# A change to a kernel

A Trainium2 kernel in raw Bass. Each change is traced through the code before it is run; then its result is given, and at the end why.

## The inputs

From the reference program:

~~~python
D_MODEL = 1024
BATCH = 1
SEQ = 2048
DEPTH = 1
DEC_BATCH = 1
DEC_SEQ = 32
PAST_LEN = 128
CHUNK = 64
EPS = 1e-6
LRU_W = D_MODEL // 2
LRU_HEADS = 8
LRU_HD = LRU_W // LRU_HEADS
CONV_W = 4
LRU_C = 8.0
SSM_W = D_MODEL - LRU_W
SSM_H = 16
SSM_G = SSM_W // SSM_H
SSM_P = 64
MIX_W = LRU_W + SSM_W
IN_W = 2 * LRU_W + SSM_W
D_FF = -(-8 * D_MODEL // (3 * 256)) * 256
kernel_name = "hymba_rglru_s5_streaming_step"
~~~

The reference program's inputs, by name, type and shape:

~~~text
x_prompt: float32 [1, 2048, 1024]
x_sample: float32 [1, 32, 1024]
state_conv: float32 [1, 1, 3, 512]
state_lru: float32 [1, 1, 512]
state_ssm_re: float32 [1, 1, 32, 64]
state_ssm_im: float32 [1, 1, 32, 64]
norm_mix: float32 [1, 1024]
w_in: float32 [1, 1024, 1536]
conv_w: float32 [1, 4, 512]
conv_b: float32 [1, 512]
lru_wa: float32 [1, 8, 64, 64]
lru_ba: float32 [1, 512]
lru_wx: float32 [1, 8, 64, 64]
lru_bx: float32 [1, 512]
lru_lambda: float32 [1, 512]
ssm_lambda_re: float32 [1, 32, 64]
ssm_lambda_im: float32 [1, 32, 64]
ssm_b_re: float32 [1, 32, 64, 16]
ssm_b_im: float32 [1, 32, 64, 16]
ssm_c_re: float32 [1, 32, 16, 64]
ssm_c_im: float32 [1, 32, 16, 64]
ssm_d: float32 [1, 512]
ssm_log_dt: float32 [1, 32]
ssm_w_glu: float32 [1, 512, 512]
ssm_b_glu: float32 [1, 512]
norm_lru_out: float32 [1, 512]
norm_ssm_out: float32 [1, 512]
w_out: float32 [1, 1024, 1024]
norm_ffn: float32 [1, 1024]
w_gate: float32 [1, 1024, 2816]
w_up: float32 [1, 1024, 2816]
w_down: float32 [1, 2816, 1024]
norm_final: float32 [1024]
~~~

## The kernel

This version passes the check below. Parts that the changes do not touch are left out, as marked.

~~~python
import math
from contextlib import ExitStack
import concourse.bass as bass
from concourse import mybir
F32 = mybir.dt.float32
F32R = mybir.dt.float32r
ALU = mybir.AluOpType
ACT = mybir.ActivationFunctionType
P = 128
D = 1024
SEQ, DEC_SEQ = 2048, 32
BLOCKS = 1
# ... lines 13 to 15 left out
NB, T0, T = 5, 416, 416
LAST = NB - 1
# ... lines 18 to 27 left out
KD = D // P
# ... lines 29 to 34 left out
D_FF = 2816
NF = D_FF // P
NPAIR = NF // 2
CONV_W = 4
# ... lines 39 to 48 left out
U = KD * P
RING, LEAD_HI, LEAD_LO = 6, 3, 2
assert TPL + TS == T and TPL % L == 0 and T0 == T and T % L == 0 and GROUPS[-1][-1] == LAST
def width(b):
    return T if b else T0
# ... lines 54 to 58 left out
def here(b):
    return slice(T0 + (b - 1) * T, T0 + b * T) if b else slice(0, T0)
IN_ORDER = [("us", 0), ("us", 1), ("us", 2), ("us", 3), ("xl", 0), ("xl", 1), ("gl", 0), ("gl", 1),
            ("gl", 2), ("gl", 3), ("xl", 2), ("xl", 3)]
MIXER = [(15, ('sq1', 0)), (16, ('sq1', 1)), (18, ('sq1', 2)), (19, ('sq1', 3)), (20, ('s1h', 0)), (21, ('n1', 0)), (21, ('h1', 0)), (23, ('h1', 1)), (23, ('h1', 2)), (23, ('h1', 3)), (25, ('gl', 0)), (25, ('us', 0)), (25, ('us', 1)), (25, ('us', 2)), (25, ('us', 3)), (25, ('zst', 0)), (25, ('zst', 1)), (25, ('zst', 2)), (25, ('zst', 3)), (26, ('xl', 0)), (27, ('cv', 0)), (28, ('xl', 1)), (28, ('cv', 1)), (28, ('zl', 0)), (28, ('zl', 1)), (28, ('zl', 2)), (28, ('zl', 3)), (28, ('gl', 1)), (29, ('ga', 0)), (29, ('ga', 1)), (30, ('bx', 0)), (30, ('bx', 1)), (30, ('la', 0)), (30, ('lb', 0)), (31, ('lc', 0)), (31, ('xl', 2)), (31, ('s5', 0)), (33, ('ld', 0)), (33, ('gl', 2)), (33, ('cv', 2)), (33, ('s5', 1)), (34, ('s5', 2)), (34, ('gl', 3)), (34, ('s5', 3)), (35, ('xl', 3)), (35, ('ld', 1)), (35, ('cv', 3)), (36, ('s5', 4)), (36, ('ga', 2)), (36, ('bx', 2)), (37, ('ga', 3)), (37, ('bx', 3)), (37, ('s5', 5)), (37, ('s5', 6)), (37, ('la', 1)), (37, ('gst', 0)), (38, ('lb', 1)), (38, ('lc', 1)), (38, ('s5', 7)), (39, ('gld', 0)), (41, ('nls', 0)), (41, ('ld', 2)), (41, ('s5', 8)), (42, ('ld', 3)), (42, ('s5', 9)), (43, ('s5', 10)), (43, ('gst', 1)), (43, ('gs', 0)), (43, ('nls', 1)), (44, ('s5', 11)), (44, ('s5', 12)), (45, ('s5', 13)), (46, ('s5', 14)), (47, ('gst', 2)), (47, ('s5', 15)), (47, ('gld', 1)), (48, ('s5', 16)), (49, ('gs', 1)), (49, ('s5', 17)), (49, ('gst', 3)), (50, ('slh', 0)), (50, ('gld', 2)), (50, ('gld', 3)), (51, ('nl', 0)), (51, ('ml', 0)), (51, ('gs', 2)), (52, ('ml', 1)), (53, ('gs', 3)), (54, ('glu', 0)), (54, ('glu', 1)), (55, ('ns', 0)), (57, ('ms', 0)), (57, ('ms', 1)), (58, ('out', 0)), (58, ('out', 1)), (58, ('out', 2)), (58, ('out', 3)), (58, ('out', 4)), (58, ('out', 5)), (58, ('out', 6)), (58, ('out', 7)), (58, ('sq2', 0)), (58, ('s2h', 0)), (59, ('n2', 0)), (61, ('h2', 0)), (63, ('h2', 1)), (64, ('h2', 2)), (65, ('h2', 3))]
TURNING = [(15, ('sq1', 0)), (19, ('sq1', 1)), (19, ('sq1', 2)), (19, ('sq1', 3)), (19, ('s1h', 0)), (21, ('n1', 0)), (21, ('h1', 0)), (23, ('h1', 1)), (23, ('h1', 2)), (23, ('h1', 3)), (23, ('zst', 0)), (24, ('zst', 1)), (25, ('us', 0)), (25, ('us', 1)), (25, ('us', 2)), (25, ('us', 3)), (25, ('gl', 0)), (26, ('xl', 0)), (26, ('cv', 0)), (26, ('xl', 1)), (27, ('zst', 2)), (28, ('ga', 0)), (29, ('zl', 0)), (29, ('cv', 1)), (29, ('gl', 1)), (29, ('ga', 1)), (29, ('zst', 3)), (29, ('s5', 0)), (29, ('bx', 0)), (30, ('la', 0)), (30, ('bx', 1)), (31, ('lb', 0)), (31, ('gl', 2)), (31, ('zl', 1)), (32, ('s5', 1)), (32, ('s5', 2)), (32, ('ld', 0)), (33, ('lc', 0)), (33, ('s5', 3)), (33, ('xl', 2)), (33, ('gl', 3)), (33, ('xl', 3)), (33, ('cv', 2)), (34, ('s5', 4)), (34, ('ld', 1)), (34, ('cv', 3)), (35, ('s5', 5)), (35, ('gst', 0)), (35, ('bx', 2)), (36, ('ga', 2)), (37, ('ga', 3)), (37, ('bx', 3)), (37, ('s5', 6)), (37, ('la', 1)), (38, ('lb', 1)), (39, ('lc', 1)), (39, ('zl', 2)), (39, ('s5', 7)), (40, ('ld', 2)), (40, ('s5', 8)), (41, ('gst', 1)), (41, ('gld', 0)), (41, ('s5', 9)), (43, ('ld', 3)), (43, ('gs', 0)), (43, ('gld', 1)), (44, ('s5', 10)), (44, ('zl', 3)), (44, ('nls', 0)), (45, ('gs', 1)), (45, ('nls', 1)), (45, ('s5', 11)), (46, ('s5', 12)), (47, ('s5', 13)), (47, ('gst', 2)), (48, ('s5', 14)), (49, ('s5', 15)), (50, ('s5', 16)), (50, ('slh', 0)), (51, ('nl', 0)), (51, ('s5', 17)), (51, ('gld', 2)), (51, ('gs', 2)), (51, ('gst', 3)), (52, ('ml', 0)), (52, ('ml', 1)), (52, ('gld', 3)), (53, ('gs', 3)), (54, ('glu', 0)), (54, ('glu', 1)), (55, ('ns', 0)), (56, ('ms', 0)), (57, ('ms', 1)), (58, ('out', 0)), (58, ('out', 1)), (58, ('out', 2)), (58, ('out', 3)), (58, ('out', 4)), (58, ('out', 5)), (58, ('out', 6)), (58, ('out', 7)), (58, ('sq2', 0)), (58, ('s2h', 0)), (59, ('n2', 0)), (61, ('h2', 0)), (63, ('h2', 1)), (63, ('h2', 2)), (65, ('h2', 3))]
THIRD = [(21, ('h1', 0)), (23, ('h1', 1)), (23, ('h1', 2)), (23, ('h1', 3)), (25, ('gl', 0)), (26, ('xl', 0)), (27, ('cv', 0)), (28, ('xl', 1)), (28, ('cv', 1)), (28, ('gl', 1)), (29, ('ga', 0)), (29, ('ga', 1)), (30, ('bx', 0)), (30, ('bx', 1)), (30, ('la', 0)), (30, ('lb', 0)), (31, ('lc', 0)), (31, ('xl', 2)), (33, ('ld', 0)), (33, ('gl', 2)), (33, ('cv', 2)), (34, ('gl', 3)), (35, ('xl', 3)), (35, ('ld', 1)), (35, ('cv', 3)), (36, ('ga', 2)), (36, ('bx', 2)), (37, ('ga', 3)), (37, ('bx', 3)), (37, ('la', 1)), (38, ('lb', 1)), (38, ('lc', 1)), (39, ('gld', 0)), (41, ('nls', 0)), (41, ('ld', 2)), (42, ('ld', 3)), (43, ('gs', 0)), (43, ('nls', 1)), (47, ('gld', 1)), (49, ('gs', 1)), (50, ('slh', 0)), (50, ('gld', 2)), (50, ('gld', 3)), (51, ('nl', 0)), (51, ('ml', 0)), (51, ('gs', 2)), (52, ('ml', 1)), (53, ('gs', 3)), (54, ('glu', 0)), (54, ('glu', 1)), (55, ('ns', 0)), (57, ('ms', 0)), (57, ('ms', 1)), (58, ('out', 0)), (58, ('out', 1)), (58, ('out', 2)), (58, ('out', 3)), (58, ('out', 4)), (58, ('out', 5)), (58, ('out', 6)), (58, ('out', 7)), (58, ('sq2', 0)), (58, ('s2h', 0)), (59, ('n2', 0)), (61, ('h2', 0)), (63, ('h2', 1)), (64, ('h2', 2)), (65, ('h2', 3))]
EARLY_US = [(4, ('xr', 0)), (7, ('e1', 0)), (7, ('sq1', 0)), (9, ('sq1', 1)), (9, ('e1', 1)), (9, ('sq1', 2)), (10, ('sq1', 3)), (11, ('e1', 2)), (11, ('s1h', 0)), (12, ('zst', 0)), (12, ('e1', 3)), (12, ('n1', 0)), (12, ('ue', 0)), (12, ('us', 0)), (12, ('us', 1)), (12, ('us', 2)), (12, ('ue', 1)), (12, ('us', 3)), (13, ('ue', 2)), (13, ('ue', 3)), (15, ('zst', 1)), (17, ('zst', 2)), (20, ('zst', 3))]
SECOND = [(25, ('cv', 0)), (25, ('xc', 0)), (25, ('xc', 1)), (26, ('cv', 1)), (27, ('bx', 0)), (27, ('ga', 0)), (28, ('bx', 1)), (28, ('ga', 1)), (29, ('la', 0)), (31, ('xc', 2)), (32, ('lb', 0)), (33, ('ld', 0)), (33, ('lc', 0)), (34, ('ld', 1)), (34, ('cv', 2)), (35, ('xc', 3)), (36, ('cv', 3)), (37, ('ga', 2)), (38, ('bx', 2)), (38, ('ga', 3)), (38, ('bx', 3)), (38, ('lb', 1)), (38, ('la', 1)), (40, ('lc', 1)), (43, ('nls', 0)), (44, ('ld', 2)), (44, ('gld', 0)), (44, ('gld', 1)), (46, ('ld', 3)), (47, ('gs', 0)), (47, ('gs', 1)), (47, ('gld', 2)), (49, ('gs', 2)), (49, ('nls', 1)), (49, ('slh', 0)), (50, ('gld', 3)), (50, ('nl', 0)), (51, ('gs', 3)), (52, ('ml', 0)), (53, ('glu', 0)), (53, ('ml', 1)), (53, ('glu', 1)), (55, ('ns', 0)), (57, ('ms', 0)), (57, ('ms', 1)), (58, ('out', 0)), (58, ('out', 1)), (58, ('out', 2)), (58, ('out', 3)), (58, ('out', 4)), (58, ('out', 5)), (58, ('out', 6)), (58, ('out', 7)), (58, ('sq2', 0)), (59, ('s2h', 0)), (59, ('n2', 0)), (61, ('h2', 0)), (63, ('h2', 1)), (63, ('h2', 2)), (65, ('h2', 3))]
# ... lines 68 to 73 stand in the diff
        order = []
        for i in range(NF):
            order += [("gate", b, i), ("up", b, i)]
            if i % 2 == 0:
                order += [("dn", b * NPAIR + i // 2 - 1, h) if b or i else None for h in range(2)]
        for place, step in enumerate(order):
            out += [step] if step else []
            if (b, place) == (0, 0):
                out.append(("n2", 0, 0))
            if b:
                out += [(kind, b - 1, j) for at, (kind, j) in LEAVING if at == place]
            if b and b + 1 < NB and place == X_LOAD:
                out.append(("x", b + 1, 0))
            if b + 1 < NB:
# ... lines 88 to 102 stand in the diff
NU = len(SRC)
EARLY = 4
def raw(kind, b, j):
    return kind in ("us", "xl", "gl") and b < 2
SPLIT = {u: i for i, u in enumerate(u for u, s in enumerate(SRC) if not raw(*s))}
OWN = list(SPLIT)[:2 + EARLY]
assert [SRC[u] for u in OWN] == [("glu", 0, 0), ("glu", 0, 1)] + [("out", 0, j) for j in range(EARLY)]
def split_here(u):
    return u < NU and u in SPLIT and u not in OWN
def early(kind, b, j):
    return kind == "out" and b == 0 and j < EARLY
MOVE = STEPS.index(("mv", 0, 0))
# ... lines 115 to 117 left out
for _k, _b, _j in STEPS:
    if _k in ("ck", "bt"):
        PREP[(_k, _j, 0)] = len(PREP)
        PREP[(_k, _j, 1)] = len(PREP)
USE = {}
# ... lines 123 to 129 stand in the diff
        USE[(_k, _b, _j, 1)] = len(USE)
    elif _k == "s5":
# ... lines 132 to 135 left out
PREP_END = max(STEPS.index((k, 0, KL - 1)) for k in ("ck", "bt"))
OPEN_END = STEPS.index(("glu", 0, 0))
# ... lines 138 to 140 left out
for _key in USE:
    _own = {"y5": "s5", "v5": "s5"}.get(_key[0], _key[0])
    _at = STEPS.index(("s5", GROUPS[_key[1]][0], _key[2] + 2 * (_key[0] == "y5")) if _own == "s5" else _key[:3])
# ... lines 144 to 149 left out
    TURN[_key] = TURNS[BANK[_key]]
    TURNS[BANK[_key]] += 1
# ... lines 152 to 158 stand in the diff
    return which != "ns" and sums(which, b) > 0 and b > 0 and (which, b) != ("nf", LAST)
HALVED = {n: i for i, n in enumerate(("n" + k[1:-1], b) for k, b, _ in STEPS if k in HALVES and halved("n" + k[1:-1], b))}
SQ_AT = {n: sum(NCH[w] for w, _ in NORMS[:i]) for i, n in enumerate(NORMS)}
SUM_AT = {n: sum(sums(*w) for w in NORMS[:i]) for i, n in enumerate(NORMS)}
# ... lines 163 to 166 left out
def build(nc, a, outs):
    with ExitStack() as ctx:
        def sem(name):
            return ctx.enter_context(nc.semaphore(name))
# ... lines 171 to 178 left out
        ones = sb("ones", [P, P])
# ... lines 180 to 191 left out
        w_hl = [at(f"w_hl{i}", [P, 2, U], F32R, R0 + i * 8 * U) for i in range(RING)]
# ... lines 193 to 196 left out
        tmp = sb("tmp", [P, 8, T])
        sum_hl = [at(f"sum_hl{i}", [P, T], F32R, YL + 4 * T * (KL + i)) for i in (3, 6)]
        xl = sb("xl", [P, T + 2 * (CONV_W - 1)])
        rstd = sb("rstd", [P, T])
        U5 = top[0]
        u5_wide = [sb(f"u5_wide{i}", [P, GE, W5 - 2]) for i in range(2)]
        rstd2 = at("rstd2", [P, T], F32, U5)
        u5_own = [at(f"u5_own{i}", [P, GE, C5], F32, U5 + 4 * i * GE * C5) for i in range(KL)]
        x_acc, act_hl = [], []
# ... lines 206 to 221 left out
        ff_hl = sb("ff_hl", [P, 3, 2, T], F32R)
# ... lines 223 to 266 left out
        acc = ctx.enter_context(nc.psum_tensor("acc", [P, 8, 512], F32))
        GATE, UP, DN = 0, 1, 2
# ... lines 269 to 274 left out
        G_MIX, G_FFN, G_FIN, G_LRU, G_SSM = 0, 8, 16, 24, 28
        B_A, B_X, B_GLU, CONV, CONVB, LAM = 32, 36, 40, 44, 60, 64
        SGN, HPI, EPSC, CL, NCL, N2CL = 0, 2, 3, 4, 8, 12
        def v1(c):
            return vec[:, c:c + 1]
        def sm(c):
            return small[:, c:c + 1]
        par_a, par_b, par_c, consts = sem("par_a"), sem("par_b"), sem("par_c"), sem("consts")
        dt_done, ang_done, pow_done, pl_done = sem("dt_done"), sem("ang_done"), sem("pow_done"), sem("pl_done")
        c1_done, ck_prod, kj_free, kj_done = sem("c1_done"), sem("ck_prod"), sem("kj_free"), sem("kj_done")
        c1_st = [sem(f"c1_st{i}") for i in range(2)]
        k_st, zero_st, kt_st = [sem(f"k_st{i}") for i in range(2)], sem("zero_st"), sem("kt_st")
        bm_done, btT_done, v_st = sem("bm_done"), sem("btT_done"), [sem(f"v_st{i}") for i in range(KL)]
        bt_prod, rho_done = sem("bt_prod"), sem("rho_done")
        tq_step, tab_done, cos_done, sin_done, trho_done = [sem(n) for n in ("tq_step", "tab_done", "cos_done", "sin_done", "trho_done")]
        t_st, tau_done, bb_done = [[sem(f"t_st{n}{i}") for i in range(4)] for n in range(3)], sem("tau_done"), sem("bb_done")
        x_half = [sem(f"x_half{i}") for i in range(2)]
        x_in = [sem(f"x_in{i}") for i in range(2)]
        w_in = [sem(f"w_in{i}") for i in range(RING)]
        w_hi, w_lo = sem("w_hi"), sem("w_lo")
        m_full, m_free = sem("m_full"), [sem(f"m_free{i}") for i in range(8)]
        gate_full, up_full, dn_full = sem("gate_full"), sem("up_full"), sem("dn_full")
        gate_free, up_free, dn_free = sem("gate_free"), sem("up_free"), sem("dn_free")
        mix_read, gate_act, gate_scaled = sem("mix_read"), sem("gate_act"), sem("gate_scaled")
        early_full, early_free = sem("early_full"), sem("early_free")
        next_in, gelu_done = sem("next_in"), sem("gelu_done")
        xc_done, moved = sem("xc_done"), sem("moved")
        ff_hi, ff_lo = sem("ff_hi"), sem("ff_lo")
        v_step, a_step = sem("v_step"), sem("a_step")
        sq_done, sum_done, rstd_done = sem("sq_done"), sem("sum_done"), sem("rstd_done")
        sum_hi, sum_lo = sem("sum_hi"), sem("sum_lo")
        h_made, h_hi, h_lo = sem("h_made"), sem("h_hi"), sem("h_lo")
        conv_done, bx_done, gates_done, q_done = sem("conv_done"), sem("bx_done"), sem("gates_done"), sem("q_done")
        sqrt_done, ylru_done = sem("sqrt_done"), sem("ylru_done")
        z_st, u_in = [sem(f"z_st{e}") for e in range(KL)], [sem(f"u_in{e}") for e in range(KL)]
        v_in, y_in, t_in = [[sem(f"{n}_in{i}") for i in range(k)] for n, k in (("v", 3), ("y", 3), ("t", 3))]
        t_wide = [sem(f"t_wide{i}") for i in range(WIDE)]
        w_done, p_made, x_made, p_done = sem("w_done"), sem("p_made"), sem("x_made"), sem("p_done")
# ... lines 313 to 318 stand in the diff
            eng.wait_ge(m_full, USE[key] + 1)
            return BANK[key]
        def m_freed(key):
            return m_free[BANK[key]]
        def wait_evacuated(eng, key):
            eng.wait_ge(m_free[BANK[key]], TURN[key] + 1)
# ... lines 325 to 336 left out
        DN_BANK = (DN, DN + 1, DN + 2, GATE, UP, DN, DN + 1, DN + 2)
        DN_GATE, DN_UP = DN_BANK.index(GATE), DN_BANK.index(UP)
        def dn_before(n):
            b, d = n // KD, n % KD
            used = [m for m in range(d) if DN_BANK[m] == DN_BANK[d]]
            if used:
                return b * KD + used[-1] + 1
            return (b - 1) * KD + max(m for m in range(KD) if DN_BANK[m] == DN_BANK[d]) + 1 if b else 0
# ... lines 345 to 376 left out
        def _(sp):
# ... lines 378 to 425 left out
            for step in STEPS:
                kind, b, j = step
                if kind == "x" and b:
                    if b >= 2:
                        sp.wait_ge(y_st[b % 2], 32 * (b // 2))
# ... lines 431 to 435 left out
                elif kind == "xr" and b == AHEAD:
                    sp.wait_ge(up_full, (AHEAD - 2) * NF)
                    sp.dma_start(ahead[:, :, 1, :], a["x"][0][:, :, here(b)]).then_inc(next_in, 16)
                elif kind == "xr":
                    sp.dma_start(rows1[:, :, 0:T], a["x"][0][:, :, here(1)]).then_inc(next_in, 16)
                elif kind == "mv":
                    sp.wait_ge(h_made, 2 * KD)
                    sp.wait_ge(bm_done, KL)
                    sp.wait_ge(ck_prod, 2 * KL)
# ... lines 445 to 461 stand in the diff
                    sp.dma_start(y_dram[:, j * GE:(j + 1) * GE, 0:P], c1t[j % 2][:, :, 1:9, :].rearrange("p g t h -> p g (t h)"))\
                      .then_inc(c1_st[j % 2], 16)
# ... lines 464 to 585 left out
        def _(po):
            po.memset(ones[:], 1.0).then_inc(consts, 1)
            po.memset(small[:, HPI:HPI + 1], math.pi / 2).then_inc(consts, 1)
            po.memset(small[:, EPSC:EPSC + 1], EPS).then_inc(consts, 1)
            po.memset(zero[:], 0.0).then_inc(consts, 1)
            po.wait_ge(consts, 4)
            for q in range(KL):
                po.dma_start(k_dram[:, q * GE:(q + 1) * GE, 0:7 * HG], zero[:]).then_inc(zero_st, 16)
            def sum_up(which, b, m):
                n = SUM_AT[(which, b)]
                po.wait_ge(sq_done, SQ_AT[(which, b)] + m + 1)
                if m == 1:
                    i = NORM_N[(which, b)]
                    if i:
                        k, o = NORMS[i - 1]
                        po.wait_ge(m_full, USE[(k, o, 0)] + 1)
                    if which == "nl":
                        po.wait_ge(ylru_done, KL * (b + 1))
                else:
                    po.wait_ge(sum_done, n + m - 1)
# ... lines 606 to 608 left out
            for kind, b, j in STEPS:
# ... lines 610 to 614 left out
                elif kind == "glu":
                    for m in (2 * j, 2 * j + 1):
                        if 0 < m <= sums("ns", b):
                            sum_up("ns", b, m)
                elif kind == "out" and j >= 2:
                    sum_up("n2", b, j - 1)
                elif kind == "gate" and b == 0:
                    po.wait_ge(gate_act, j + 1)
                    po.tensor_tensor(f_g[:, j % 2, 0:width(0)], f_g[:, j % 2, 0:width(0)], rstd2[:, 0:width(0)], ALU.mult)\
# ... lines 624 to 629 stand in the diff
                elif kind == "s5" and j < GP:
                    gi, t, s = GRP[b], j, j % 2
                    gt, n5, w = gi * GP + j, cols5(gi), cols5(gi) + 2
                    tab, made, turned, states_ = table_of(gt), s5w[w][s], s5p[w], s5x[w][s]
                    po.wait_ge(w_done, gt + 1)
                    if gt >= 2:
                        n = gt - 2
                        po.wait_ge(m_full, USE[("y5", n // GP, n % GP)] + 1)
                    po.tensor_tensor(turned[:, 0], made[:, 0], tab[:, 0], ALU.mult).then_inc(p_made, 1)
                    po.wait_ge(p_made, gt + 1)
# ... lines 640 to 647 left out
                    po.wait_ge(x_made, gt + 1)
                    ends = 1 + (gi == NG - 1)
                    po.tensor_copy(carry5[:, 2 * t:2 * t + 2, 0:ends], states_[:, :, n5:n5 + ends]).then_inc(p_done, 1)
                elif kind == "ck":
                    po.wait_ge(kj_free, 2 * j + 2)
                    po.wait_ge(bb_done, 1)
                    po.tensor_tensor(kj[j % 2][:, :, 0, :], kj[j % 2][:, :, 0, :], dd[:, j * GE:(j + 1) * GE, :], ALU.add)\
                      .then_inc(kj_done, 1)
                elif kind == "tb":
                    def made(ins):
                        made_n[0] += 1
                        ins.then_inc(tq_step, 1)
                        po.wait_ge(tq_step, made_n[0])
                    g = slice(j * GQ, (j + 1) * GQ)
                    if j == 0:
                        po.wait_ge(tau_done, 1)
                        po.wait_ge(par_b, 80)
# ... lines 665 to 684 left out
        def _(act):
# ... lines 686 to 690 left out
            def weight_hi(u):
# ... lines 692 to 697 left out
                act.wait_ge(w_in[u % RING], 16 * (u // RING + 1))
                act.activation(w_hl[u % RING][:, 0, :], w_raw[u % RING][:], ACT.Copy).then_inc(w_hi, 1)
            def square(which, b, k, src):
                n = SUM_AT[(which, b)]
                if not sums(which, b):
                    act.activation(first_sq(b, k), src, ACT.Square).then_inc(sq_done, 1)
# ... lines 704 to 708 left out
                act.activation(tmp[:, 6 + k % 2, 0:width(b)], src, ACT.Square).then_inc(sq_done, 1)
            def root(step):
                act.preload_act_table(ACT.Sqrt)
                bank, tk = wait_m(act, step), width(step[1])
                act.activation(root_of(step), acc[:, bank, 0:tk], ACT.Sqrt, bias=sm(EPSC), scale=1.0 / (NCH[step[0]] * P))\
                   .then_inc(m_freed(step), 1)
            def scaled_silu(j):
                act.wait_ge(gate_free, j + 1)
                act.activation(f_g[:, j % 2, 0:T0], f_g[:, j % 2, 0:T0], ACT.Silu).then_inc(gate_act, 1)
            def hidden_hi(c):
                act.wait_ge(up_free, c + 1)
                if c >= 3:
                    act.wait_ge(dn_full, ((c - 3) // 2 + 1) * KD)
                act.activation(ff_hl[:, c % 3, 0, 0:width(c // NF)], f_g[:, c % 2, 0:width(c // NF)], ACT.Copy).then_inc(ff_hi, 1)
            hidden = []
            for step in STEPS:
                kind, b, j = step
                tk = width(b // NPAIR if kind == "dn" else b)
                if step in PLACE and split_here(PLACE[step] + LEAD_HI):
# ... lines 728 to 734 stand in the diff
                    act.wait_ge(consts, 4)
                    act.activation(pz[:, 0, :], p5[:, 2, :], ACT.Exp).then_inc(dt_done, 1)
                    link(act.activation(pz[:, 16, 0:KL], vec[:, LAM:LAM + KL], ACT.Abs))
                    act.activation(pz[:, 17, 0:KL], pz[:, 16, 0:KL], ACT.Exp, scale=-1.0).then_inc(dt_done, 1)
                elif kind == "pq":
                    act.wait_ge(ang_done, 1)
                    act.activation(rho[0:NP_], pz[0:NP_, 1, 0:GP], ACT.Exp, scale=float(L))
                    act.activation(rho[NP_:P], pz[NP_:P, 1, GP:G], ACT.Exp, scale=float(L)).then_inc(rho_done, 1)
# ... lines 743 to 745 left out
                    act.activation(pt[0][:], pt[1][:], ACT.Sin, bias=sm(HPI), scale=-1.0).then_inc(pow_done, 1)
                elif kind == "ck":
# ... lines 748 to 751 left out
                    for half in range(2):
                        act.wait_ge(ck_prod, 2 * j + half + 1)
                        act.activation(kj[j % 2][:, 4 * half:4 * half + 4].rearrange("p g j h -> p (g j h)"),
                                       acc[0:HG, PREP[("ck", j, half)] % 5, :], ACT.Copy).then_inc(kj_free, 1)
                elif kind == "bt":
                    for half in range(2):
                        act.wait_ge(bt_prod, 2 * j + half + 1)
                        act.activation(btT[j][:, 4 * half:4 * half + 4, :].rearrange("p g c -> p (g c)"),
                                       acc[:, PREP[("bt", j, half)] % 5, :], ACT.Copy).then_inc(btT_done, 1)
                elif kind == "ts":
# ... lines 762 to 766 left out
                    act.activation(q1[:], q2[:], ACT.Sin, bias=sm(HPI), scale=-TWO_PI).then_inc(cos_done, 1)
                    act.wait_ge(cos_done, j + 1)
                    act.activation(q2[:], q0[:], ACT.Sin, scale=TWO_PI)
                    act.activation(q3[:], q0[:], ACT.Sin, scale=-TWO_PI).then_inc(sin_done, 1)
# ... lines 771 to 835 left out
                elif kind == "gg":
                    wait_evacuated(act, ("gl", b, j))
                    row = (kept if b else y_lru)[:, j, 0:tk]
# ... lines 839 to 864 left out
                elif kind == "s5" and j >= 2:
# ... lines 866 to 868 left out
                    act.activation(heads5(gi, o)[:, :, 0:n5], acc[:, bank, 0:2 * n5].rearrange("p (q c) -> p q c", q=2),
                                   ACT.Gelu_apprx_tanh).then_inc(m_freed(("y5", gi, o)), 1)
                elif kind == "gs":
# ... lines 872 to 880 left out
                    act.activation(tokens(act_hl[b % 2][:, KL + j, 0, 0:tk]), natural(zs[:, j]), ACT.Copy).then_inc(g_hi, 1)
                elif kind == "ml":
                    for k in (2 * j, 2 * j + 1):
                        act.wait_ge(nrm, 2 * KL * b + k + 1)
                        act.activation(act_hl[b % 2][:, k, 0, 0:tk], y_lru[:, k, 0:tk], ACT.Copy).then_inc(nrm_hi, 1)
                elif kind == "glu":
                    for g, n in enumerate((2 * j, 2 * j + 1)):
# ... lines 888 to 890 left out
                        act.activation(natural(tmp[:, n % 2, 0:tk].rearrange("p (s c) -> p s c", s=L)),
                                       tokens(acc[:, bank, 0:tk]), ACT.Sigmoid, bias=v1(B_GLU + n))\
                           .then_inc(m_freed((*step, g)), 1)
                    for n in (2 * j, 2 * j + 1):
                        act.wait_ge(yssm_done, b * KL + n + 1)
                        square("ns", b, n, flat(zs[:, n]))
                elif kind == "ms":
                    for k in (2 * j, 2 * j + 1):
                        act.wait_ge(nrm, 2 * KL * b + KL + k + 1)
                        act.activation(tokens(act_hl[b % 2][:, KL + k, 0, 0:tk]), natural(zs[:, k]), ACT.Copy).then_inc(nrm_hi, 1)
                elif kind == "out" and j:
                    wait_row(act, b, j - 1)
                    square("n2", b, j - 1, x_acc[b % 2][:, j - 1, 0:tk])
# ... lines 904 to 909 stand in the diff
                    act.activation(sum_hl[0][:], tmp[:, 2, :], ACT.Copy).then_inc(sum_hi, 1)
                elif kind in ("n1", "nl", "ns", "n2", "nf"):
                    root(step)
                    if step == ("n2", 0, 0):
                        scaled_silu(0)
                elif kind == "gate":
# ... lines 916 to 921 left out
                    if c >= 2:
                        act.wait_ge(ff_lo, c - 1)
                    act.activation(f_g[:, c % 2, 0:tk], acc[:, GATE, 0:tk], ACT.Silu).then_inc(gate_free, 1)
# ... lines 925 to 927 left out
        def _(pe):
            def three(out, w, x, first, last):
                pe.matmul(out, w(0), x(0), start=first, stop=False)
                pe.matmul(out, w(0), x(1), start=False, stop=False)
                return pe.matmul(out, w(1), x(0), start=False, stop=last)
            def m_bank(key):
                if TURN[key]:
                    pe.wait_ge(m_free[BANK[key]], TURN[key])
                elif BANK[key] < SH:
                    pe.wait_ge(kj_free, 2 * KL)
                    pe.wait_ge(btT_done, 2 * KL)
                return BANK[key]
# ... lines 940 to 948 left out
            def product(out, u, c0, x, kn, ready=None):
                slot = w_hl[u % RING]
                for k in range(kn):
                    if ready:
                        ready(k)
                    ins = three(out, lambda s: slot[:, s, c0 + k * P:c0 + (k + 1) * P], lambda s: x(s, k), k == 0, k == kn - 1)
                return ins
            def downs(b, j):
                return max(0, b * NPAIR - 1 + (j + 1) // 2)
            def gates(m):
                return min(2 * m + 3, NB * NF)
            def hidden_x(b):
                return lambda s, k: act_hl[b % 2][:, k, s, 0:width(b)]
            for step in STEPS:
                kind, b, j = step
# ... lines 964 to 969 stand in the diff
                    pe.wait_ge(c1_done, j + 1)
                    for half in range(2):
                        bank = prep_bank(("ck", j, half))
                        for g in range(4 * half, 4 * half + 4):
                            ins = pe.matmul(acc[0:HG, bank, (g % 4) * P:(g % 4 + 1) * P], bb[:, 0, j * GE + g, :],
# ... lines 975 to 984 left out
                elif kind in ("n1", "nl", "ns", "n2", "nf"):
                    if step == ("n1", 0, 0):
                        pe.wait_ge(consts, 4)
                    if not sums(kind, b):
# ... lines 989 to 992 left out
                        ins.then_inc(m_full, 1)
                        continue
                    if halved(kind, b):
# ... lines 996 to 998 left out
                        pe.matmul(acc[:, bank, 0:tk], ones[:].bitcast(F32R), sum_hl[1][:], start=False, stop=True).then_inc(m_full, 1)
# ... lines 1000 to 1002 left out
                    if (kind, b) in URGENT:
                        pe.matmul(acc[:, bank, 0:tk], ones[:], tmp[:, 2, 0:tk], start=True, stop=False)
                        pe.wait_ge(sq_done, SQ_AT[(kind, b)] + NCH[kind])
                        pe.matmul(acc[:, bank, 0:tk], ones[:], tmp[:, 7, 0:tk], start=False, stop=True).then_inc(m_full, 1)
                        continue
                    pe.matmul(acc[:, bank, 0:tk], ones[:], tmp[:, 2, 0:tk], start=True, stop=True).then_inc(m_full, 1)
# ... lines 1009 to 1076 left out
                elif kind == "out":
                    bank = m_bank(step)
                    ready = (lambda k: pe.wait_ge(nrm_lo, 2 * KL * b + k + 1)) if j == 0 else None
                    if (b, j) == (0, KD - 1):
# ... lines 1081 to 1085 left out
                        ins.then_inc(m_full, 1)
                        continue
                    product(acc[:, bank, 0:tk], UNIT[step], 0, hidden_x(b), KD, ready).then_inc(m_full, 1)
                elif kind == "gate":
                    c = chunk(b, j)
                    if c:
                        pe.wait_ge(gate_free, c)
                    else:
                        pe.wait_ge(early_free, EARLY)
                    if downs(b, j):
                        pe.wait_ge(dn_free, (downs(b, j) - 1) * KD + DN_GATE + 1)
                    ready = (lambda k: pe.wait_ge(h_lo, split_at("h2", b) + k + 1)) if j == 0 else None
                    product(acc[:, GATE, 0:tk], UNIT[step], 0, hidden_x(b), KD, ready).then_inc(gate_full, 1)
                elif kind == "up":
                    c = chunk(b, j)
                    if c:
                        pe.wait_ge(up_free, c)
# ... lines 1103 to 1108 stand in the diff
                        pe.wait_ge(ff_lo, 2 * b + 2)
                    for d in range(4 * j, 4 * j + 4):
                        n = b * KD + d
                        if dn_before(n):
                            pe.wait_ge(dn_free, dn_before(n))
                        elif DN_BANK[d] >= EARLY:
                            pe.wait_ge(m_free[DN_BANK[d]], TURNS[DN_BANK[d]])
                        if d == DN_GATE:
                            pe.wait_ge(gate_free, gates(b))
                        elif d == DN_UP:
                            pe.wait_ge(up_free, gates(b))
                        out = acc[:, DN_BANK[d], 0:tk]
                        for q in range(2):
                            slot, c = w_hl[(u + q) % RING], (2 * b + q) % 3
# ... lines 1123 to 1125 left out
        def _(v):
# ... lines 1127 to 1131 left out
            def tt(out, x, y, op):
                return v.tensor_tensor(out, x, y, op)
            def stt(out, x, s, y, op0, op1):
                return v.scalar_tensor_tensor(out=out, in0=x, scalar=s, in1=y, op0=op0, op1=op1)
            MUL, ADD, SUB = ALU.mult, ALU.add, ALU.subtract
# ... lines 1137 to 1231 left out
            def weight_lo(u):
                v.wait_ge(w_hi, SPLIT[u] + 1)
                slot = w_hl[u % RING]
                tt(slot[:, 1, :], w_raw[u % RING][:], slot[:, 0, :].bitcast(F32), SUB).then_inc(w_lo, 1)
            def hidden_lo(c):
                v.wait_ge(ff_hi, c + 1)
                tk = width(c // NF)
                tt(ff_hl[:, c % 3, 1, 0:tk], f_g[:, c % 2, 0:tk], ff_hl[:, c % 3, 0, 0:tk].bitcast(F32), SUB).then_inc(ff_lo, 1)
# ... lines 1240 to 1282 left out
            def states(gi, t):
# ... lines 1284 to 1300 left out
                ins.then_inc(m_freed(key), 1)
# ... lines 1302 to 1310 left out
                link(v.tensor_tensor_scan(made[:, 0].rearrange("p q c -> p (q c)"), tab[:, 2].rearrange("p q c -> p (q c)"),
                                          into[:].rearrange("p q c -> p (q c)"), 0.0, MUL, ADD))
                tt(made[0:NP_, 1], made[NP_:P, 0], tab[NP_:P, 1], MUL)
                tt(made[NP_:P, 1], made[0:NP_, 0], tab[0:NP_, 1], MUL).then_inc(w_done, 1)
            hidden = []
            for step in STEPS:
                kind, b, j = step
                tk = width(b // NPAIR if kind == "dn" else b)
                if step in PLACE and split_here(PLACE[step] + LEAD_LO):
# ... lines 1320 to 1325 stand in the diff
                        if age == 2 or (kind == "dn" and c <= 2 * b + 1):
                            hidden_lo(c)
                    hidden = [(c, age) for c, age in hidden if not (age == 2 or (kind == "dn" and c <= 2 * b + 1))]
# ... lines 1329 to 1356 left out
                elif kind in ("h1", "h2"):
# ... lines 1358 to 1366 left out
                    gain = G_MIX if kind == "h1" else G_FFN
# ... lines 1368 to 1445 left out
                elif kind == "ml":
                    v.wait_ge(rstd_done, NORM_N[("nl", b)] + 1)
                    for k in (2 * j, 2 * j + 1):
                        stt(y_lru[:, k, 0:tk], y_lru[:, k, 0:tk], v1(G_LRU + k), rstd[:, 0:tk], MUL, MUL).then_inc(nrm, 1)
# ... lines 1450 to 1453 left out
                elif kind == "glu":
                    for g, n in enumerate((2 * j, 2 * j + 1)):
                        wait_evacuated(v, (*step, g))
                        tt(flat(zs[:, n]), flat(zs[:, n]), tmp[:, n % 2, 0:tk], MUL).then_inc(yssm_done, 1)
                elif kind == "ms":
                    v.wait_ge(rstd_done, NORM_N[("ns", b)] + 1)
                    for k in (2 * j, 2 * j + 1):
                        stt(flat(zs[:, k]), flat(zs[:, k]), v1(G_SSM + k), rstd[:, 0:tk], MUL, MUL).then_inc(nrm, 1)
# ... lines 1462 to 1466 left out
                elif kind == "out":
# ... lines 1468 to 1471 left out
                    bank, freed = (j, early_free) if early(*step) else (wait_m(v, step), m_freed(step))
                    tt(x_acc[b % 2][:, j, 0:tk], x_acc[b % 2][:, j, 0:tk], acc[:, bank, 0:tk], ADD).then_inc(freed, 1)
                elif kind == "y":
                    v.wait_ge(rstd_done, NORM_N[("nf", b)] + 1)
                    for k in (2 * j, 2 * j + 1):
                        row = x_acc[b % 2][:, k, 0:tk]
                        stt(row, row, v1(G_FIN + k), rstd[:, 0:tk], MUL, MUL).then_inc(y_done, 1)
                elif kind == "gate" and b == 0 and j:
                    scaled_gate(j)
                elif kind == "up":
# ... lines 1482 to 1484 left out
                    else:
                        v.wait_ge(gate_free, c + 1)
# ... lines 1487 to 1492 stand in the diff
                        n = b * KD + d
                        v.wait_ge(dn_full, n + 1)
                        tt(x_acc[o][:, d, 0:tk], x_acc[o][:, d, 0:tk], acc[:, DN_BANK[d], 0:tk], ADD).then_inc(dn_free, 1)
def _layout(inp):
# ... lines 1497 to 1500 left out
    xs = np.zeros((BLOCKS, TB, D), np.float32)
# ... lines 1502 to 1550 left out
def kernel(**inputs):
# ... lines 1552 to 1558 left out
    outs = {k: nc.dram_tensor(f"out_{k}", s, F32, kind="ExternalOutput").ap() for k, s in shapes.items()}
# ... lines 1560 to 1572 left out
~~~

## The check

Each version is built for the chip and then run in the instruction-level simulator with its race detector on. The run must end, and the outputs must be finite and agree with the reference within bounds. A version can fail by a data race, a semaphore race, a deadlock, NaN or inf, wrong values, a read of memory that it has not written, or a refusal by the build. The simulator fills memory that was never written with NaN and refuses most reads of bytes that still belong to an earlier tile.

## Change 1, to the kernel above

~~~diff
--- before.py
+++ after.py
@@ -68,6 +68,9 @@
 LEAVING = [(4, ('nfs', 0)), (4, ('nfs', 1)), (5, ('nfs', 2)), (5, ('nfs', 3)), (8, ('sfh', 0)), (9, ('nf', 0)), (10, ('y', 0)), (10, ('y', 1)), (11, ('yst', 0)), (11, ('y', 2)), (12, ('y', 3)), (12, ('yst', 1))]
 X_LOAD = 14
 FIRST = [('x', 0), ('pa', 0), ('sq1', 0), ('h1', 0), ('sq1', 1), ('xr', 0, 1), ('sq1', 2), ('pq', 0), ('pb', 0), ('sq1', 3), ('h1', 1), ('tb', 0), ('h1', 2), ('n1', 0), ('h1', 3), ('sq1', 0, 1), ('h1', 0, 1), ('tb', 1), ('us', 0), ('us', 1), ('ts', 0), ('sq1', 1, 1), ('ue', 0), ('tr', 0), ('tt', 0), ('pc', 0), ('c1', 0), ('h1', 1, 1), ('ue', 1), ('us', 2), ('us', 3), ('ck', 0), ('zst', 0), ('ue', 2), ('cs', 0), ('sq1', 2, 1), ('sq1', 3, 1), ('ue', 3), ('tb', 2), ('c1', 1), ('zst', 1), ('h1', 2, 1), ('cs', 1), ('zst', 2), ('h1', 3, 1), ('zst', 3), ('ts', 1), ('xl', 0), ('ck', 1), ('xe', 0), ('tr', 1), ('ks', 0), ('ks', 1), ('c1', 2), ('ge', 0), ('ts', 2), ('c1', 3), ('gl', 0), ('tb', 3), ('cs', 2), ('n1', 0, 1), ('ck', 2), ('ue', 0, 1), ('tt', 1), ('ck', 3), ('bm', 0), ('cs', 3), ('ks', 2), ('us', 0, 1), ('ue', 1, 1), ('bm', 1), ('zst', 0, 1), ('tr', 2), ('tt', 2), ('gg', 0), ('ks', 3), ('us', 1, 1), ('bt', 0), ('zl', 0), ('us', 2, 1), ('bm', 2), ('bt', 1), ('kt', 0), ('vs', 0), ('bm', 3), ('ts', 3), ('cv', 0), ('gl', 1), ('us', 3, 1), ('bt', 2), ('vs', 1), ('tr', 3), ('bt', 3), ('tt', 3), ('vs', 2), ('ge', 1), ('ue', 2, 1), ('ue', 3, 1), ('vs', 3), ('xe', 1), ('pl', 0), ('gg', 1), ('fv', 0), ('ft', 0), ('xl', 1), ('zst', 1, 1), ('zst', 2, 1), ('ft', 1), ('fv', 1), ('zl', 1), ('ft', 2), ('ge', 2), ('gl', 2), ('fy', 0), ('ga', 0), ('gg', 2), ('cv', 1), ('s5', 0), ('bx', 0), ('bx', 1), ('lb', 0), ('ga', 1), ('fv', 2), ('la', 0), ('zst', 3, 1), ('mv', 0), ('lc', 0), ('xe', 2), ('ld', 0), ('xl', 2), ('gg', 3), ('zl', 2), ('s5', 1), ('gl', 3), ('cv', 2), ('ld', 1), ('xl', 3), ('ga', 2), ('xe', 3), ('ge', 3), ('s5', 2), ('s5', 3), ('cv', 3), ('gl', 0, 1), ('s5', 4), ('zl', 3), ('s5', 5), ('ga', 3), ('xl', 0, 1), ('ge', 0, 1), ('gst', 0), ('bx', 2), ('bx', 3), ('s5', 6), ('la', 1), ('s5', 7), ('xe', 0, 1), ('lc', 1), ('lb', 1), ('gl', 1, 1), ('ge', 1, 1), ('s5', 8), ('s5', 9), ('ld', 2), ('gst', 1), ('s5', 10), ('s5', 11), ('ld', 3), ('xl', 1, 1), ('gg', 0, 1), ('s5', 12), ('s5', 13), ('gst', 2), ('xe', 1, 1), ('nls', 0), ('xl', 2, 1), ('wc', 0), ('nls', 1), ('s5', 14), ('s5', 15), ('gg', 1, 1), ('xe', 2, 1), ('gs', 0), ('gld', 0), ('xl', 3, 1), ('wc', 1), ('nl', 0), ('xe', 3, 1), ('s5', 16), ('gst', 3), ('gld', 1), ('gld', 2), ('gld', 3), ('s5', 17), ('ml', 0), ('wc', 2), ('wc', 3), ('gs', 1), ('gs', 2), ('gl', 2, 1), ('gs', 3), ('wc', 4), ('ml', 1), ('glu', 0), ('glu', 1), ('wc', 5), ('oa', 0), ('ge', 2, 1), ('ns', 0), ('x', 0, 1), ('oa', 1), ('ms', 0), ('ms', 1), ('oa', 2), ('oa', 3), ('gg', 2, 1), ('out', 0), ('out', 1), ('out', 2), ('out', 3), ('out', 4), ('out', 5), ('out', 6), ('h2', 0), ('out', 7), ('gl', 3, 1), ('gg', 3, 1), ('ge', 3, 1), ('h2', 1), ('h2', 2), ('sq2', 0)]
+ENDING = [("dq", LAST, 0)] + [("dl", LAST, k) for k in range(KD)] + [("yg", LAST, 0), ("yg", LAST, 1), ("nh", LAST, 0), ("nr", LAST, 0)] \
+    + [(kind, LAST, k) for k in range(KD) for kind in (("yp",) if k < 2 else ("yh",))] + [("st", LAST, i) for i in (1, 2, 0, 3)]
+FIRST_HALF = 4
 def steps():
     out = [(kind, b[0] if b else 0, j) for kind, j, *b in FIRST]
     for b in range(NB):
@@ -88,15 +91,14 @@
                 out += [(kind, b + 1, j) for at, (kind, j) in (SECOND, TURNING, THIRD, MIXER)[b] if at == place]
             if b + 2 == AHEAD:
                 out += [(kind, AHEAD, j) for at, (kind, j) in EARLY_US if at == place]
-    out += [("dn", NB * NPAIR - 1, h) for h in range(2)]
-    out += [("nfs", LAST, i) for i in range(4)] + [("nf", LAST, 0)]
-    out += [(kind, LAST, i) for i in range(4) for kind in ("y", "yst")]
-    return out
+    return out + ENDING
 STEPS = steps()
 UNIT, SRC, PLACE = {}, [], {}
 for _s in STEPS:
-    if _s[0] in ("us", "xl", "gl", "glu", "out", "gate", "up", "dn"):
+    if _s[0] in ("us", "xl", "gl", "glu", "out", "gate", "up", "dn") or _s == ENDING[0]:
         PLACE[_s] = len(PLACE)
+        if _s == ENDING[0]:
+            _s = ("dn", NB * NPAIR - 1, 0)
         for _t in [_s] if _s[0] != "dn" else [("dn", _s[1], h) for h in range(2 - 2 * _s[2])]:
             UNIT[_t] = len(SRC)
             SRC.append(_t)
@@ -123,7 +125,7 @@
 for _k, _b, _j in STEPS:
     if early(_k, _b, _j):
         continue
-    if _k in ("us", "xl", "gl", "out", "n1", "nl", "ns", "n2", "nf"):
+    if _k in ("us", "xl", "gl", "out", "n1", "nl", "ns", "n2", "nf", "nh"):
         USE[(_k, _b, _j)] = len(USE)
     elif _k in ("ga", "glu"):
         USE[(_k, _b, _j, 0)] = len(USE)
@@ -152,7 +154,7 @@
 NORMS = [(k, b) for k, b, _ in STEPS if k in ("n1", "nl", "ns", "n2", "nf")]
 HALVES = ("s1h", "slh", "s2h", "sfh")
 NCH = {"n1": KD, "nl": KL, "ns": KL, "n2": KD, "nf": KD}
-URGENT = (("nl", 0), ("ns", 0), ("n2", 0), ("nf", LAST))
+URGENT = (("nl", 0), ("ns", 0), ("n2", 0))
 def sums(which, b):
     return 0 if which == "n1" and b < 2 else NCH[which] - (2 if (which, b) in URGENT else 1)
 def halved(which, b):
@@ -313,6 +315,8 @@
         g_st, ys_in = [sem(f"g_st{e}") for e in range(KL)], [sem(f"ys_in{e}") for e in range(KL)]
         g_hi, g_lo, yssm_done = sem("g_hi"), sem("g_lo"), sem("yssm_done")
         nrm, nrm_hi, nrm_lo = sem("nrm"), sem("nrm_hi"), sem("nrm_lo")
+        tail_full, tail_added, tail_sq, tail_sum = [sem(f"tail_{n}") for n in ("full", "added", "sq", "sum")]
+        tail_rstd, tail_copied, tail_gain, tail_y = [sem(f"tail_{n}") for n in ("rstd", "copied", "gain", "y")]
         y_done, y_st, st_out = sem("y_done"), [sem(f"y_st{i}") for i in range(2)], sem("st_out")
         block = ctx.enter_context(nc.Block())
         def wait_m(eng, key):
@@ -445,17 +449,23 @@
                     sp.wait_ge(v_st[0], 16)
                     sp.wait_ge(v_st[1], 16)
                     sp.dma_start(made1[:], rows1[:]).then_inc(moved, 16)
-                elif kind == "nf" and b == LAST:
+                elif kind == "nh":
                     sp.wait_ge(p_done, NG * GP)
                     sp.dma_start(outs["s5"], carry5[:]).then_inc(st_out, 16)
                     sp.wait_ge(conv_done, NB * KL)
                     sp.dma_start(outs["conv"], conv_st[:]).then_inc(st_out, 16)
                     sp.wait_ge(ylru_done, NB * KL)
                     sp.dma_start(outs["lru"], lru_st[:]).then_inc(st_out, 16)
+                elif kind == "st":
+                    if j:
+                        sp.wait_ge(y_done, LAST * KD + 2 * j)
+                    else:
+                        sp.wait_ge(tail_y, 2)
+                    sp.dma_start(outs["y"][0][:, 2 * j:2 * j + 2, here(LAST)], x_acc[LAST % 2][:, 2 * j:2 * j + 2, 0:T])\
+                      .then_inc(y_st[LAST % 2], 16)
                 elif kind == "yst":
-                    n = 4 if b < LAST else 2
-                    sp.wait_ge(y_done, b * KD + n * j + n)
-                    sp.dma_start(outs["y"][0][:, n * j:n * j + n, here(b)], x_acc[b % 2][:, n * j:n * j + n, 0:width(b)])\
+                    sp.wait_ge(y_done, b * KD + 4 * j + 4)
+                    sp.dma_start(outs["y"][0][:, 4 * j:4 * j + 4, here(b)], x_acc[b % 2][:, 4 * j:4 * j + 4, 0:width(b)])\
                       .then_inc(y_st[b % 2], 16)
                 elif kind == "cs":
                     sp.wait_ge(c1_done, j + 1)
@@ -624,6 +634,16 @@
                       .then_inc(gate_scaled, 1)
                 elif kind == "sq2" and b:
                     sum_up("n2", b, KD - 1)
+                elif kind == "dl" and 1 <= j <= 5:
+                    po.wait_ge(tail_sq, j + 1)
+                    if j > 1:
+                        po.wait_ge(tail_sum, j - 1)
+                    po.tensor_tensor(tmp[:, 0, :], tmp[:, 0, :], tmp[:, j, :], ALU.add).then_inc(tail_sum, 1)
+                elif kind == "yp":
+                    po.wait_ge(tail_gain, j + 1)
+                    po.wait_ge(tail_copied, 1)
+                    row = x_acc[LAST % 2][:, j, :]
+                    po.tensor_tensor(row, row, rstd2[:], ALU.mult).then_inc(tail_y, 1)
                 elif kind in HALVES and halved("n" + kind[1:-1], b):
                     po.wait_ge(sum_hi, HALVED[("n" + kind[1:-1], b)] + 1)
                     po.tensor_tensor(sum_hl[1][:], tmp[:, 2, :], sum_hl[0][:].bitcast(F32), ALU.subtract).then_inc(sum_lo, 1)
@@ -728,7 +748,7 @@
                     weight_hi(PLACE[step] + LEAD_HI)
                 elif kind == "wc":
                     weight_hi(OWN[j])
-                if kind in ("gate", "up", "dn") and hidden:
+                if kind in ("gate", "up", "dn", "dq") and hidden:
                     hidden_hi(hidden.pop())
                 if kind == "pa":
                     act.wait_ge(par_a, 64)
@@ -904,6 +924,20 @@
                 elif kind == "sq2":
                     wait_row(act, b, KD - 1)
                     square("n2", b, KD - 1, x_acc[b % 2][:, KD - 1, 0:tk])
+                elif kind == "dq":
+                    act.preload_act_table(ACT.Sqrt)
+                elif kind == "dl":
+                    act.wait_ge(tail_added, j + 1)
+                    act.activation(tmp[:, j, :], x_acc[LAST % 2][:, j, :], ACT.Square).then_inc(tail_sq, 1)
+                elif kind == "yg":
+                    row = x_acc[LAST % 2][:, j, :]
+                    act.activation(row, row, ACT.Copy, scale=v1(G_FIN + j)).then_inc(tail_gain, 1)
+                elif kind == "nh":
+                    bank = wait_m(act, step)
+                    act.activation(rstd[:], acc[:, bank, 0:T], ACT.Sqrt, bias=sm(EPSC), scale=1.0 / D).then_inc(m_freed(step), 1)
+                elif kind == "nr":
+                    act.wait_ge(tail_rstd, 1)
+                    act.activation(rstd2[:], acc[:, DN_BANK[0], 0:T], ACT.Copy).then_inc(tail_copied, 1)
                 elif kind in HALVES and halved("n" + kind[1:-1], b):
                     n = ("n" + kind[1:-1], b)
                     act.wait_ge(sum_done, SUM_AT[n] + sums(*n))
@@ -964,6 +998,8 @@
                 tk = width(b // NPAIR if kind == "dn" else b)
                 if step in UNIT and raw(*step):
                     pe.wait_ge(w_in[UNIT[step] % RING], 16 * (UNIT[step] // RING + 1))
+                elif step == ENDING[0]:
+                    pe.wait_ge(w_lo, SPLIT[UNIT[("dn", NB * NPAIR - 1, 0)]] + 2)
                 elif step in UNIT and (kind, j % 2) != ("dn", 1):
                     pe.wait_ge(w_lo, SPLIT[UNIT[step]] + (2 if kind == "dn" else 1))
                 if kind == "ck":
@@ -1103,6 +1139,39 @@
                     if downs(b, j):
                         pe.wait_ge(dn_free, (downs(b, j) - 1) * KD + DN_UP + 1)
                     product(acc[:, UP, 0:tk], UNIT[step], 0, hidden_x(b), KD).then_inc(up_full, 1)
+                elif kind == "nh":
+                    bank = m_bank(step)
+                    pe.wait_ge(tail_sum, 5)
+                    pe.matmul(acc[:, bank, 0:T], ones[:], tmp[:, 0, :], start=True, stop=False)
+                    for k in (6, 7):
+                        pe.wait_ge(tail_sq, k + 1)
+                        ins = pe.matmul(acc[:, bank, 0:T], ones[:], tmp[:, k, :], start=False, stop=k == 7)
+                    ins.then_inc(m_full, 1)
+                elif kind == "dq":
+                    pair_ = NB * NPAIR - 1
+                    u, c = UNIT[("dn", pair_, 0)], 2 * pair_ % 3
+                    pe.wait_ge(ff_lo, 2 * pair_ + 1)
+                    for d in range(FIRST_HALF):
+                        pe.wait_ge(dn_free, dn_before(pair_ * KD + d))
+                        if d == DN_GATE:
+                            pe.wait_ge(gate_free, NB * NF)
+                        slot = w_hl[u % RING]
+                        three(acc[:, DN_BANK[d], 0:T], lambda s: slot[:, s, d * P:(d + 1) * P], lambda s: ff_hl[:, c, s, :], True, False)
+                elif kind == "dl":
+                    pair_ = NB * NPAIR - 1
+                    u, d = UNIT[("dn", pair_, 0)], j
+                    if d == 0:
+                        pe.wait_ge(ff_lo, 2 * pair_ + 2)
+                    elif d == DN_UP:
+                        pe.wait_ge(dn_free, dn_before(pair_ * KD + d))
+                        pe.wait_ge(up_free, NB * NF)
+                    elif d > DN_UP:
+                        pe.wait_ge(tail_added, DN_BANK.index(DN_BANK[d]) + 1)
+                    for q in (1,) if d < FIRST_HALF else (0, 1):
+                        slot, c = w_hl[(u + q) % RING], (2 * pair_ + q) % 3
+                        ins = three(acc[:, DN_BANK[d], 0:T], lambda s: slot[:, s, d * P:(d + 1) * P], lambda s: ff_hl[:, c, s, :],
+                                    q == 0, q == 1)
+                    ins.then_inc(tail_full, 1)
                 elif kind == "dn":
                     u = UNIT[("dn", b, 0)]
                     if j == 0:
@@ -1320,6 +1389,10 @@
                     weight_lo(PLACE[step] + LEAD_LO)
                 elif kind == "wc":
                     weight_lo(OWN[j])
+                if step == ENDING[0]:
+                    for c, age in hidden:
+                        hidden_lo(c)
+                    hidden = []
                 if kind in ("gate", "up", "dn"):
                     hidden = [(c, age + 1) for c, age in hidden]
                     for c, age in hidden:
@@ -1487,6 +1560,18 @@
                     v.wait_ge(up_full, c + 1)
                     tt(f_g[:, c % 2, 0:tk], f_g[:, c % 2, 0:tk], acc[:, UP, 0:tk], MUL).then_inc(up_free, 1)
                     hidden.append((c, 0))
+                elif kind == "dl":
+                    v.wait_ge(tail_full, j + 1)
+                    row = x_acc[LAST % 2][:, j, :]
+                    tt(row, row, acc[:, DN_BANK[j], 0:T], ADD).then_inc(tail_added, 1)
+                elif kind == "nr":
+                    wait_evacuated(v, ("nh", LAST, 0))
+                    v.reciprocal(acc[:, DN_BANK[0], 0:T], rstd[:]).then_inc(tail_rstd, 1)
+                    v.wait_ge(tail_rstd, 1)
+                elif kind == "yh":
+                    v.wait_ge(tail_sq, j + 1)
+                    row = x_acc[LAST % 2][:, j, :]
+                    stt(row, row, v1(G_FIN + j), acc[:, DN_BANK[0], 0:T], MUL, MUL).then_inc(y_done, 1)
                 elif kind == "dn":
                     o = b // NPAIR % 2
                     for d in range(4 * j, 4 * j + 4):
~~~

### Trace

1. The diff, hunk by hunk.
   - `ENDING` replaces the last `dn` pair, `nfs`, `nf`, `y` and `yst` of block 4.
   - `steps()` returns `out + ENDING`, and `dq` takes the place and units of `("dn", 54, 0)`.
   - `USE` gains `nh`; `URGENT` loses `("nf", LAST)`.
   - Eight `tail_` semaphores are added.
   - SP: final state stores move to `nh`, and `st` stores two rows each.
   - Pool: `dl` 1..5 adds into `tmp[:, 0]`; `yp` scales rows 0 and 1 by `rstd2`.
   - ACT: `dq` pops hidden work and preloads Sqrt. `dl` squares, `yg` applies the gain, `nh` takes the root, `nr` copies PSUM to `rstd2`.
   - PE: `dq` starts four products, `dl` finishes eight, `nh` sums.
   - DVE: flush of `hidden` at `dq`, `dl` add, `nr` reciprocal into PSUM, `yh` final multiply.

2. Units. NB*NPAIR is 55, so the pair is 54. `_s` becomes `("dn", 54, 0)`, and `range(2 - 0)` makes two units, NU-2 and NU-1. `PLACE[dq]` is NU-2. The step before, up 21, has place NU-3, and its `LEAD_LO` reaches NU-1, so both units are split before DVE reaches `dq`. `PLACE[dq] + 2` is NU, which `split_here` refuses. PE waits `w_lo` for `SPLIT[...] + 2`, both units. The dropped second place had nothing to prepare.

3. Hidden chunks. Chunk 108 is appended at up 20, ages over `dn` 53 halves 0 and 1, and is split at the latter. Chunk 109 is appended at up 21. Does anybody split it? On ACT, `dq` joined the pop list, so `hidden_hi(109)` runs. It waits `up_free` 110 and `dn_full` ((106)//2+1)*8 = 432, pairs 0..53, all issued before. On DVE the flush at `ENDING[0]` calls `hidden_lo(109)`, which waits `ff_hi` 110. PE `dq` waits `ff_lo` 109 and `dl` 0 waits 110. No cycle: PE `dq` needs only chunk 108, and 109 needs nothing from `dq`.

4. PE `dq`. `DN_BANK` is (2,3,4,0,1,2,3,4). For d = 0, 1, 2, `dn_before(432+d)` is 53*8 + 6, 7, 8, the last readers of banks 2, 3 and 4. For d = 3 it is 53*8+4, and `gate_free` 110 covers the last Silu in bank 0. Slot c is 108 % 3 = 0, the slot of chunk 108. Each group starts with first=True in its own bank and stays open.

5. PE `dl`. For j = 0..3 only q=1 runs: c = 109 % 3 = 1, first False, last True. Could another start flag clear the open group? Between `dq` and `dl` 3 nothing else writes banks 2, 3, 4, 0, so has_written survives, and `nh` comes later in its own bank. For j = 4, bank 1 waits `dn_free` 53*8+5 and `up_free` 110. For j = 5, 6, 7 the waits are `tail_added` 1, 2, 3, the DVE reads of banks 2, 3, 4. DVE adds j only after `tail_full` j+1. PE completes matmuls in order, so a count on the last matmul stands for the group.

6. Squares and sum. ACT square j waits `tail_added` j+1 and writes `tmp[:, j]` over full T; T0 equals T. Older readers of `tmp` precede the last norm's `m_full` or earlier DVE work. Pool j=1 waits `tail_sq` 2, which covers planes 0 and 1. Pool j=2..5 waits `tail_sum` 1..4 and its own plane. PE waits `tail_sum` 5 for plane 0, then `tail_sq` 7 and 8 for planes 6 and 7. Eight planes, each counted once: 0..5 in the sum, 6 and 7 direct. The ones matmul over P partitions with scale 1.0/D gives the mean.

7. Bank of `nh`. The assignment lines 144 to 149 are left out, so the number is not known. `STEPS.index(("nh", 4, 0))` exists, the key takes a turn like the others, and `m_bank`, `wait_m`, `m_freed` and `wait_evacuated` use the same key. `m_full` sees it last, in `USE` order.

8. Names that lost their step. `NORMS` no longer lists `("nf", 4)`, and the later `nf` reads of that key went with `nfs`, `y` and `yst`. `sum_up` indexes only listed norms. `halved` still names the pair, harmlessly.

9. The root and its inverse. ACT writes `rstd` after `m_full`; its last DVE readers ran before `tail_added` 8. DVE waits `m_free`, then reciprocal writes fp32 into bank 2, a legal 4-byte PSUM write. Bank 2's last user was `dl` 5, whose add is an earlier DVE instruction. `v.wait_ge(tail_rstd, 1)` closes DVE's own read-after-write.

10. Who reads bank 2 next? ACT `nr` waits `tail_rstd` 1 and reads `acc[:, DN_BANK[0]]`. DVE `yh` k=2 waits `tail_rstd` 1 and `tail_sq` 3, long met, and reads the same bank. Nothing orders the two reads. The Trainium skill's page on PSUM says reads by two engines in one bank and quadrant collide too, so on silicon this is a hazard. As a memory race both are reads with no writer left: PE has ended, and DVE writes bank 2 no more. Whether the check counts a read pair as a bank conflict is not settled by the printed lines. This is the main risk.

11. Rows out. ACT `yg` 0 and 1 scale rows 0 and 1 in place, after their squares on the same queue. Pool waits `tail_gain` j+1 and `tail_copied` 1. `rstd2` aliases the `U5` area; its s5 and block 0 gate uses ended many steps before. DVE `yh` k waits `tail_sq` k+1, so the square has read the row. It takes one PSUM tensor and one SBUF tensor, which the engine allows. Copy with a `[P, 1]` scale is within what ACTIVATE takes.

12. Stores. `y_done` holds 32 before the ending. `st` 1 waits 34 (rows 2, 3), `st` 2 waits 36 (rows 4, 5), `st` 0 waits `tail_y` 2, and `st` 3 waits 38 (rows 6, 7). Six `yh` give exactly 38. Four stores of 16 match the four former `yst` increments of block 4, so any final wait on `y_st[0]` keeps its total. Each new tail semaphore has one incrementing engine.

13. Deadlock walk: PE `dl` 7 needs add 2; `nh` needs square 7, which needs add 7, then `dl` 7. ACT does `yg` before `nh`, needing nothing more. DVE `nr` needs ACT `nh`, and ACT `nr` needs DVE `nr`. The chain ends.

14. Weighing. Counts, banks, flags and values agree everywhere printed. The riskiest new access is the pair of reads of bank 2 by ACT `nr` and DVE `yh`. Against the write, `act.wait_ge(tail_rstd, 1)` and `v.wait_ge(tail_rstd, 1)` close it; between the reads nothing does. The forecast is a pass, with a bank conflict as the chief alternative.

Verdict before the run: it passes the check (chance of passing: 64 in 100).

### Result

The version failed with a data race.

~~~text
PsumBankConflict: PSUM bank conflict (core 0): DVE READ(acc) and the earlier Activation READ(acc) both use PSUM bank 2, partitions 0-31, and nothing orders them: the earlier instruction is Activation instruction #1263 and engine DVE is only synchronized with Activation instructions through #1262.
Prior Instruction I-5573 : ACT Activation wait:S[tail_rstd]>=1 out=[dt.float32@rstd2_81_set:[[416, 128], [1, 416]]] in=[dt.float32@acc_set+1024:[[4096, 128], [1, 416]], 0, 1, 0] func=ActivationFunctionType.Copy  update:S[tail_copied]++1
Current Instruction I-23064 : DVE TensorScalarPtr wait:S[tail_sq]>=3 out=[dt.float32@x_acc0_86_set+832:[[3328, 128], [1, 416]]] in=[dt.float32@x_acc0_86_set+832:[[3328, 128], [1, 416]], dt.float32@vec_52_set+18:[[68, 128], [1, 1]], dt.float32@acc_set+1024:[[4096, 128], [1, 416]]] op0=AluOpType.mult reverse0=False op1=AluOpType.mult reverse1=False apply_transpose=False is_tensor_scalar_addr=False is_scalar_tensor_tensor=True is_tensor_tensor_scan=False negate_second_output=False  update:S[y_done]++1
~~~

## Trying a fix

Step 10 found it: the prior instruction is ACT's `nr` copy, #1263; the current one is `yh` for row 2, waiting only `tail_sq` 3. Both read bank 2. DVE must wait `tail_copied` 1; placed in `nr`, that covers all six `yh` reads.

~~~diff
--- before.py
+++ after.py
@@ -1569,4 +1569,5 @@
                     v.reciprocal(acc[:, DN_BANK[0], 0:T], rstd[:]).then_inc(tail_rstd, 1)
                     v.wait_ge(tail_rstd, 1)
+                    v.wait_ge(tail_copied, 1)
                 elif kind == "yh":
                     v.wait_ge(tail_sq, j + 1)
~~~

The copy's own completion now precedes every `yh` read of bank 2. No cycle arises: the copy needs only `tail_rstd` 1, which the reciprocal gives before DVE waits. No count changes, and Pool's wait for `tail_copied` 1 stays true. What the stop may have hid is the last part: Pool's rows, the stores and the left-out final waits; their printed counts agree, so a pass is likely. Chance of passing: 90 in 100.

The patched version passed the check.

The run confirms that DVE's wait for `tail_copied` 1 orders the two reads and that the rest of the ending passes; the patched version was not run on a chip. The patch cures the fault. It gives up the overlap of ACT's copy with the first `yh`. A reciprocal kept in `rstd[:]` for `yh` to read from SBUF is another place to mend; the try did not test it.

## Why change 1 failed

The rule is in the message and in the Trainium skill's page on PSUM: two engines may not use one bank and quadrant at the same time, reads included. A common wait on the reciprocal does not keep its two readers apart.

Before the change the `y` steps multiplied by `rstd[:, 0:tk]` in SBUF, so no PSUM bank was read there.

A chip would be at risk too. The page measured ScalarE reads against VectorE reads, with the error raised and mostly wrong read data. That this pair overlaps in time is likely, since one count releases both.

The trace in hindsight. Step 10 found the exact pair and wrote that "Nothing orders the two reads". It then left open "Whether the check counts a read pair as a bank conflict", and step 14 turned that doubt into a forecast of a pass.

Step 10 had already cited the rule that reads collide. That rule, with no wait between the two reads, made the conflict the better forecast before the run. In the printed lines `tail_copied` was awaited only by `po.wait_ge(tail_copied, 1)`, so DVE had no order after the copy.

Step 14's statement that banks "agree everywhere printed" does not fit that finding. The patched version passes with this one wait added, and the counts in steps 4, 5, 6 and 12, on the open groups, the sum and the stores, hold on a recount. The bank of `nh` and the older readers of `tmp` rest on lines left out.

To carry over. When a change parks a value in PSUM for both ScalarE and VectorE to read, look for a wait that orders the two reads against each other. A shared wait on the producer orders neither reader after the other, and on one bank and quadrant any two accesses by two engines conflict when nothing orders them, reads and disjoint columns included.
